# A change to a kernel

A Trainium2 kernel in raw Bass. Each change is traced through the code before it is run; then its result is given, and at the end why.

## The inputs

From the reference program:

~~~python
D_MODEL = 1024
BATCH = 1
SEQ = 512
DEPTH = 1
HEAD_DIM = 64
A_HEADS = 6
A_BRANCHES = ((128, 1), (512, 4), (2048, 16))
B_HEADS = 4
B_KEY_DIM = 32
B_VAL_DIM = 64
B_GATE_RANK = 16
B_GATE_TAU = 16.0
B_CHUNK = 16
C_HEADS = 6
C_BLOCK = 256
C_TOPK = 3
C_QCHUNK = 16
REL_BUCKETS = 32
REL_MAX_DIST = 2048
D_FF = 4 * D_MODEL
EPS = 1e-6
NEG_INF = -1e30
A_WIDTH = A_HEADS * HEAD_DIM
B_QK = B_HEADS * B_KEY_DIM
B_WIDTH = B_HEADS * B_VAL_DIM
C_WIDTH = C_HEADS * HEAD_DIM
MIX_WIDTH = A_WIDTH + B_WIDTH + C_WIDTH
IN_SIZES = (A_WIDTH, A_WIDTH, A_WIDTH, B_QK, B_QK, B_WIDTH, B_WIDTH, B_GATE_RANK, C_WIDTH, C_WIDTH, C_WIDTH)
IN_WIDTH = sum(IN_SIZES)
D_RNN = 1280
RNN_BLOCK = 64
N_RNN_BLOCKS = D_RNN // RNN_BLOCK
CONV_WIDTH = 4
LRU_C = 8.0
N_HEADS_MLA = 16
QK_NOPE = 64
QK_ROPE = 32
V_HEAD = 64
Q_LORA = 384
KV_LORA = 256
ROPE_THETA = 10000.0
Q_BLOCK = 128
D_FF_2 = 2816
FFN_CONV = 3
D_IN = D_RNN + Q_LORA + KV_LORA + QK_ROPE + 2 * D_MODEL
def setup_inputs(seed=0):
    out = dict(first_inputs(seed))
    for name, value in second_inputs(seed + 1).items():
        if name != "x":
            out[name + "_2"] = value
    return out
def setup_inputs(seed=0):
    import zlib
    import numpy as np
    out = dict(_drawn_inputs(seed))
    spreads = {}
    factors = {'norm1_w': 3.622,
     'gla_b_a': 4.137,
     'gla_norm_w': 8.0,
     'norm2_w': 3.366,
     'final_norm_w': 2.829,
     'b_ada_2': 3.409,
     'norm1_g_2': 8.0,
     'conv_b_2': 7.486,
     'b_gate_a_2': 64.0,
     'b_gate_x_2': 64.0,
     'q_norm_g_2': 8.0,
     'w_uq_2': 3.319,
     'kv_norm_g_2': 8.0,
     'norm2_g_2': 8.0,
     'ffn_conv_b_2': 33.593,
     'final_g_2': 7.708}
    for name, (base, spread) in spreads.items():
        noise = np.random.default_rng([zlib.crc32(name.encode()), seed]).standard_normal(out[name].shape)
        drawn = base * np.exp(spread * noise) if base else spread * noise
        out[name] = __import__('jax').numpy.asarray(drawn.astype(out[name].dtype))
    for name, factor in factors.items():
        out[name] = (out[name] * factor).astype(out[name].dtype)
    return out
~~~

## The kernel

This version passes the check below. Parts that the changes do not touch are left out, as marked.

~~~python
import math
from contextlib import ExitStack
import numpy as np
import concourse.bass as bass
from concourse import mybir
F32 = mybir.dt.float32
F32R = mybir.dt.float32r
I32 = mybir.dt.int32
ACT = mybir.ActivationFunctionType
ALU = mybir.AluOpType
AX_X = mybir.AxisListType.X
ds = bass.ds
P = 128
SEQ = 512
D_MODEL = 1024
KT = D_MODEL // P
TB = SEQ // P
# ... lines 18 to 20 left out
HEAD_DIM = 64
A_HEADS = C_HEADS = 6
A_BRANCHES = ((128, 1), (512, 4), (2048, 16))
B_HEADS, B_KEY, B_VAL, B_RANK, B_TAU = 4, 32, 64, 16, 16.0
REL_BUCKETS, REL_MAX_DIST = 32, 2048
A_W, C_W, B_QK, B_W = A_HEADS * HEAD_DIM, C_HEADS * HEAD_DIM, B_HEADS * B_KEY, B_HEADS * B_VAL
COL_AQ, COL_AK, COL_AV = 0, A_W, 2 * A_W
COL_B = 3 * A_W
COL_CQ = COL_B + 2 * B_QK + 2 * B_W + B_RANK
COL_CK, COL_CV = COL_CQ + C_W, COL_CQ + 2 * C_W
NB_B = 7
# ... lines 32 to 38 stand in the diff
ADA_DEEP = 4
ADA_LATE = 7
D_RNN, RNN_BLOCK, CONV_W, LRU_C = 1280, 64, 4, 8.0
RT = D_RNN // P
LOG_TERMS = tuple(range(17, 0, -2))
N_MLA, NOPE, ROPE, VH, Q_LORA, KV_LORA = 16, 64, 32, 64, 384, 256
QKD = NOPE + ROPE
# ... lines 46 to 63 left out
VEC_ROWS = []
_at = 0
for _g in VEC_GROUPS:
    VEC_ROWS.append((_at, sum(n for _, n in _g)))
# ... lines 68 to 71 left out
C_IDENT, C_STRIP = 0, P
SUM_ROWS = P // GLA_GROUP
SUM_GROUPS = SUM_ROWS // B_HEADS
C_HEADSUM = C_STRIP + SEQ
C_INVF = C_HEADSUM + 2 * SUM_ROWS - B_HEADS
C_PHASE, C_TURN, C_EPS = C_INVF + 1, C_INVF + 2, C_INVF + 3
# ... lines 78 to 91 left out
    scale = math.sqrt(HEAD_DIM)
# ... lines 93 to 101 left out
    half = ROPE // 2
# ... lines 103 to 108 left out
def repeat(eng, n, body):
    if n == 1:
        body(0)
    elif n > 1:
        with eng.Fori(0, n) as i:
            body(i)
def peeled(eng, n, body):
    body(0)
    repeat(eng, n - 1, lambda i: body(i + 1))
class Steps:
    def __init__(self, eng, sem):
        self.eng, self.sem, self.before, self.k, self.at, self.inside = eng, sem, 0, 0, 0, False
# ... lines 121 to 123 left out
        self.k, self.at, self.per, self.inside = 0, per * i, per, True
    def leave(self, rounds):
        assert self.k == self.per, (self.k, self.per)
        self.before, self.k, self.at, self.inside = self.before + self.per * rounds, 0, 0, False
    def done(self, ins):
        self.k += 1
        ins.then_inc(self.sem, 1)
        self.eng.wait_ge(self.sem, self.at + (self.before + self.k))
# ... lines 132 to 136 left out
        self.n0, self.b0, self.nb, self.ks = Phase.slots, Phase.blocks, nb, ks
        Phase.slots += nb * len(ks)
        Phase.blocks += nb * counted
    def slot(self, n):
        return (self.n0 + n) % 2
    def bank(self, b):
        return (self.b0 + b) % 2
def hybrid_stack(nc, io, out):
    Phase.slots = Phase.blocks = 0
    ctx = ExitStack()
    with ctx:
        sems = {}
        def S(name):
            if name not in sems:
                sems[name] = ctx.enter_context(nc.semaphore(name))
            return sems[name]
        top = [-(-nc.sbuf_base // 64) * 64]
        def place(name, shape, offset, dt=F32):
            return nc.alloc_sbuf_tensor_at(name, shape, dt, offset=offset)
        def size(shape):
            return 4 * int(np.prod(shape[1:]))
        def keep(name, shape, dt=F32):
# ... lines 159 to 163 left out
        actH = keep("actH", [P, KT, SEQ], F32R)
        actL_at = top[0]
        actL = keep("actL", [P, KT, SEQ], F32R)
# ... lines 167 to 171 left out
        half = keep("half", [P, TB])
# ... lines 173 to 181 left out
        T = [keep(f"T{i}", [P, SEQ]) for i in range(6)]
        R = top[0]
        END = nc.sbuf_usable_end
        ident = const[:, C_IDENT:C_IDENT + P]
        strip = const[:, C_STRIP:C_STRIP + SEQ]
        def headsum(u):
            at = C_HEADSUM + SUM_ROWS - B_HEADS * (u + 1)
            return const[:, at:at + SUM_ROWS]
        epsc = const[:, C_EPS:C_EPS + 1]
        def region(specs, start=R):
            made, at = [], start
            for name, shape, dt in specs:
                made.append(place(name, shape, at, dt))
# ... lines 195 to 209 stand in the diff
            ("wa2", [B_RANK, B_QK], F32)], R + size(bT.shape))
        UH, UL, adaacc = region([
# ... lines 212 to 231 left out
        cg, cv, act2 = region([("cg", [P, 2, SEQ], F32), ("cv", [P, 2, SEQ], F32), ("act2", [P, 2, SEQ], F32)], rest)
        yout, yrow = region([("yout", [P, 2, SEQ], F32), ("yrow", [P, TB, D_MODEL], F32)], rest)
        ps = ctx.enter_context(nc.psum_tensor("ps", [P, 8, SEQ], F32))
# ... lines 235 to 241 stand in the diff
        gOut = Phase(KT)
        gFF = [(Phase(KT, counted=False), Phase(KT, counted=False)) for _ in range(FF_GROUPS)]
# ... lines 244 to 264 left out
        s_ev = S("block_evacuated")
# ... lines 266 to 277 left out
        def landed(ph, j, i=0, per=2):
            slot = ph.slot(j)
            k = len([x for x in range(j + 1) if ph.slot(x) == slot])
            return s_raw[slot], i * (16 * loads[ph] * (per // 2)) + (slot_base[ph][slot] + 16 * loads[ph] * k)
# ... lines 282 to 301 left out
        def _(sp):
# ... lines 303 to 325 left out
            for g, names in enumerate(VEC_GROUPS):
# ... lines 327 to 329 left out
                for name, n in names:
                    if name.startswith("ffn_conv_w"):
                        src = io["ffn_conv_w_2"][int(name[-1])]
                    elif name == "conv_w_2":
                        src = io[name].rearrange("k c -> (k c)")
                    else:
                        src = io[name]
                    sp.dma_start(vrows[r:r + n, g, :], src.rearrange("(r c) -> r c", c=P)).then_inc(S("vec_loaded"), 16)
                    r += n
            for dst, src in ((onehot, io["const_onehot"]), (maskt, io["const_mask"]), (relb, io["rel_bias"]),
                             (wa2, io["gla_w_a2"])):
                sp.dma_start(dst[:], src).then_inc(S("tables_loaded"), 16)
            stream(gB, 2, 1, cols(w_in, KT, lambda i, j: COL_B + 2 * P + P * j), first=2)
            stream(gB, 2, NB_B // 2 - 2, cols(w_in, KT, lambda i, j: 2 * P * i + (COL_B + 4 * P + P * j)), first=4)
            sp.wait_ge(S("tabs_ready"), 2)
            sp.dma_start(tab_dram, tabs[:]).then_inc(S("tab_stored"), 16)
            stream(gB, 1, 1, cols(w_in, KT, lambda i, j: COL_B + P * (NB_B - 1)), first=NB_B - 1)
            sp.wait_ge(S("tab_stored"), 16)
# ... lines 348 to 350 left out
            def qk_load(c, i, j):
                slot = gQK.slot(j)
                load(gQK.n0 + c, slot, [(Wraw[slot][:], w_in[:, :, ds(P * i + bases[j], P)])])
# ... lines 354 to 391 stand in the diff
                    sp.wait_ge(S("a_logits"), 2 * TB * (p - 1))
                for e in range(2):
                    sp.dma_start(Z[:, p % 2, e, :], strip_dram[ds(2 * p + e, 1), :, :].rearrange("h p j -> (h p) j")
# ... lines 395 to 412 left out
            def ff_group(o):
                for gi in range(2):
                    for half in range(2):
                        ph = gFF[gi][half]
                        def body(q, gi=gi, half=half, ph=ph):
                            for h in range(2):
                                for j in range(2):
                                    b = 4 * q + (2 * h + j)
                                    slot = ph.slot(j)
                                    if half == 0:
                                        src = ff1[:, :, ds(P * b + (2 * KT * P * o + KT * P * gi), P)]
                                    else:
                                        src = ff2[ds(2 * o + gi, 1), :, :, ds(P * b, P)].rearrange("g p k c -> (g p) k c")
# ... lines 426 to 480 left out
            for p in range(M_PAIRS):
                slot = gHead.slot(p)
                q_even, q_odd, keys = (Wraw[slot][:, a:b, :] for a, b in ((0, QT), (QT, 2 * QT), (2 * QT, KT)))
                at = 2 * QKD * p
# ... lines 485 to 506 left out
            for t in range(TB):
                sp.wait_ge(S(f"rows_scaled{t % 2}"), t // 2 + 1)
                sp.dma_start(y_rows[:, t, :], yrow[:, t, :]).then_inc(S("stored"), 16)
            sp.wait_ge(S("stored"), 16 * TB)
        @block.gpsimd
        def _(pool):
            def low(n, slot, kts=KT):
                pool.wait_ge(s_hi, n + 1)
                nc.gpsimd.tensor_tensor(WL[slot][:, 0:kts, :], Wraw[slot][:, 0:kts, :],
                                        WH[slot][:, 0:kts, :].bitcast(F32), ALU.subtract).then_inc(s_lo, 1)
            def lows(ph, per, rounds, first=0, extra=0):
                def body(i):
                    for j in range(per):
                        low((per + extra) * i + (ph.n0 + first + j), ph.slot(first + j), ph.ks[(first + j) % len(ph.ks)])
                repeat(pool, rounds, body)
            def power(name, at=0):
                pool.wait_ge(*N(name, "mean", 1))
# ... lines 524 to 546 stand in the diff
                pool.wait_ge(S("a_recip"), TB * p + i + 1)
                nc.gpsimd.tensor_scalar(LP[:, p % 2, 0, off:off + n], LP[:, p % 2, 0, off:off + n],
# ... lines 549 to 604 left out
        def _(act):
            own = Steps(act, S("scalar_steps"))
            A = nc.scalar.activation
            def high(ph, j, n, loaded, kts=KT):
                act.wait_ge(*loaded)
                if not isinstance(n, int) or n >= 2:
                    act.wait_ge(s_mm, n - 1)
                slot = ph.slot(j)
                A(WH[slot][:, 0:kts, :], Wraw[slot][:, 0:kts, :], ACT.Copy).then_inc(s_hi, 1)
# ... lines 614 to 619 left out
            def ff_high(ph, j, o, p, at=0):
                per = FF_SLOTS
                sem, v = landed(ph, j)
# ... lines 623 to 644 left out
            for h in range(2):
                for part in range(h * X_PARTS // 2, (h + 1) * X_PARTS // 2):
                    act.wait_ge(S(f"x_loaded{part}"), 16)
# ... lines 648 to 659 left out
            act.wait_ge(s_ev, gB.b0 + NB_B)
            act.wait_ge(S("gla_zmin"), 1)
            own.done(A(T[1][:], ps[:, 2, :], ACT.Abs, bias=vec[:, VEC["gla_b_a"]:VEC["gla_b_a"] + 1]))
            own.done(A(T[1][:], T[1][:], ACT.Exp, scale=-1.0))
# ... lines 664 to 695 stand in the diff
                act.wait_ge(s_mm, gV.n0 + v + 1)
                if v >= 2:
                    act.wait_ge(S("v_turned"), v - 1)
                A(T[2 + v % 2][:], ps[:, gV.bank(v), :], ACT.Copy).then_inc(s_ev, 1)
# ... lines 700 to 712 stand in the diff
                  ).then_inc(S(pre + "_high"), 1)
            def a_exp(p, i, e):
                n, off = (i + 1) * P, i * (i + 1) // 2 * P
                act.wait_ge(S("a_logits"), 2 * TB * p + 2 * i + e + 1)
                A(LP[:, p % 2, e, off:off + n], LP[:, p % 2, e, off:off + n], ACT.Exp,
                  bias=astat[:, 0, p % 2, i, e:e + 1], scale=-1.0, accum_out=astat[:, 1, p % 2, i, e:e + 1]
                  ).then_inc(S("a_exp"), 1)
            def a_turned(p, i):
                act.wait_ge(S("a_turned"), 2 * TB * p + 2 * i + 1)
                A(PT[:, 0, 0:i + 1, i * P:(i + 1) * P],
                  ps[:, a_bank(p, i, 0), 0:(i + 1) * P].rearrange("p (k q) -> p k q", q=P), ACT.Copy
                  ).then_inc(S("a_pt0"), 1)
            def a_step(p):
                for i in range(TB):
# ... lines 727 to 736 stand in the diff
                a_step(p)
            pair_high("a", PAIRS - 1, actH)
# ... lines 739 to 754 left out
            A(nsp[:, 1, :], nsp[:, 1, :], ACT.Exp, scale=-1.0).then_inc(S("lru_exp"), 1)
# ... lines 756 to 986 left out
        def _(dve):
            own = Steps(dve, S("vector_steps"))
            V = nc.vector
            def vcol(name, k=0):
                return vec[:, VEC[name] + k:VEC[name] + k + 1]
# ... lines 992 to 1047 left out
            def low(name, k, dstL, dstH, shift):
                dve.wait_ge(*N(name, "high", k + 1))
                t = T[2 + k % 4][:]
                if shift is None:
                    V.tensor_tensor(dstL(k), t, dstH(k).bitcast(F32), ALU.subtract).then_inc(S("norm_low"), 1)
                else:
                    V.scalar_tensor_tensor(dstL(k), t, shift(k), dstH(k).bitcast(F32), ALU.add, ALU.subtract
                                           ).then_inc(S("norm_low"), 1)
# ... lines 1056 to 1058 left out
            def vectors(g, bank):
                at, n = VEC_ROWS[g]
# ... lines 1061 to 1080 left out
            dve.wait_ge(s_ev, gB.b0 + NB_B)
            own.done(V.tensor_scalar(gla_query, bT[:, 0, :], float(B_KEY ** -0.5), None, ALU.mult))
            dve.wait_ge(S("gla_z"), 1)
            V.tensor_scalar(T[0][:], ps[:, 2, :], vcol("gla_b_a"), 0.0, ALU.add, ALU.min).then_inc(S("gla_zmin"), 1)
# ... lines 1085 to 1129 stand in the diff
            dve.wait_ge(S("gla_root"), 1)
            own.done(V.reciprocal(T[0][:, 0:TB * B_HEADS], T[0][:, 0:TB * B_HEADS]))
            V.tensor_tensor(oTok[:].rearrange("p t (h v) -> p (t h) v", v=B_VAL),
                            oTok[:].rearrange("p t (h v) -> p (t h) v", v=B_VAL),
# ... lines 1134 to 1148 stand in the diff
                q = lambda t: t[:, ds(p, 1), :].rearrange("p a t -> p (a t)")
                V.tensor_tensor(q(dstL), ps[:, 7, :], q(dstH).bitcast(F32), ALU.subtract).then_inc(S(pre + "_low"), 1)
            SC_A = HEAD_DIM ** -0.5
# ... lines 1152 to 1164 left out
            def a_turned(p, i):
                dve.wait_ge(S("a_turned"), 2 * TB * p + 2 * i + 2)
                V.tensor_copy(PT[:, 1, 0:i + 1, i * P:(i + 1) * P],
                              ps[:, a_bank(p, i, 1), 0:(i + 1) * P].rearrange("p (k q) -> p k q", q=P)
                              ).then_inc(S("a_pt1"), 1)
            def a_step(p):
                if p < PAIRS:
                    dve.wait_ge(S(f"strip_loaded{p % 2}"), 32 * (p // 2 + 1))
                for i in range(TB):
# ... lines 1174 to 1181 stand in the diff
                        if p >= 1:
# ... lines 1183 to 1188 stand in the diff
                a_step(p)
            pair_low("a", PAIRS - 1, actL, actH)
            peeled(dve, KT // 2 - 1, adds(gOut, "n2"))
            adds(gOut, "n2")(KT // 2 - 1)
            dve.wait_ge(s_ev, gOut.b0 + KT)
# ... lines 1194 to 1507 left out
        def _(pe):
# ... lines 1509 to 1513 left out
            def block_product(ph, n, j, q, actin, k0, ready, evac, after=None):
                kts, last = ph.ks[q], q == len(ph.ks) - 1
                slot, bank = ph.slot(len(ph.ks) * j + q), ph.bank(j)
                pe.wait_ge(s_lo, n + 1)
                if q == 0:
                    for sem, v in evac:
                        pe.wait_ge(sem, v)
                for k in range(kts):
                    if ready is not None:
                        pe.wait_ge(*ready(k0 + k))
                    mm = three(ps[:, bank, :], WH[slot][:, k, :], WL[slot][:, k, :], actin(0, k0 + k), actin(1, k0 + k),
                               q == 0 and k == 0, last and k == kts - 1)
                    if k == kts - 1:
                        mm.then_inc(s_mm, 1)
                    if after is not None:
                        after(k)
            def free(b):
                return [(s_ev, b - 1)] if not isinstance(b, int) or b >= 2 else []
            def products(ph, per, rounds, actin, ready=None, first=0, evac=free):
                nk = len(ph.ks)
                def body(i):
                    for j in range(per):
                        k0 = 0
                        for q in range(nk):
                            block_product(ph, per * nk * i + (ph.n0 + nk * (first + j) + q), first + j, q, actin, k0,
                                          ready if j == 0 else None, evac(per * i + (ph.b0 + first + j)))
                            k0 += ph.ks[q]
                repeat(pe, rounds, body)
# ... lines 1542 to 1600 left out
            def turn_vectors(g, bank):
                n = VEC_ROWS[g][1]
                nc.tensor.transpose(ps[:, bank, 0:n], vrows[0:n, g, :], ident[0:n, 0:n]).then_inc(S("vec_transposed"), 1)
# ... lines 1604 to 1610 left out
            pe.wait_ge(S("vec_loaded"), 16 * sum(len(g) for g in VEC_GROUPS[1:]))
# ... lines 1612 to 1619 left out
            mm.then_inc(S("tabs_made"), 1)
            products(gB, 2, NB_B // 2 - 1, x_in, first=2)
# ... lines 1622 to 1650 stand in the diff
                    pe.wait_ge(S("values_turned"), v - 1)
                for t in range(TB):
                    q = slice(t * P, (t + 1) * P)
# ... lines 1654 to 1671 stand in the diff
                    pe.wait_ge(S("a_logits"), 2 * TB * p + 2 * i - 2)
                for e in range(2):
                    q = slice(HEAD_DIM * e, HEAD_DIM * (e + 1))
                    MM(ps[:, a_score_bank(i, e), 0:n], qT[q, p, i * P:(i + 1) * P], kT[q, p, 0:n], start=True, stop=True
# ... lines 1676 to 1681 stand in the diff
                        pe.wait_ge(S("a_pt1"), TB * p + i - 1)
                    if e == 1 and TB * p + i >= 1:
                        pe.wait_ge(S("a_pt0"), TB * p + i)
                    for k in range(i + 1):
# ... lines 1686 to 1715 stand in the diff
            norm_factors("n2")
            n2 = lambda k: N("n2", "low", k + 1)
# ... lines 1718 to 1946 left out
~~~

## The check

Each version is built for the chip and then run in the instruction-level simulator with its race detector on. The run must end, and the outputs must be finite and agree with the reference within bounds. A version can fail by a data race, a semaphore race, a deadlock, NaN or inf, wrong values, a read of memory that it has not written, or a refusal by the build. The simulator fills memory that was never written with NaN and refuses most reads of bytes that still belong to an earlier tile. The race detector takes semaphore waits and drains, with what follows from them, as order. Queue order serves between TensorE's matmuls and transposes, except in the row-tile case below; on another engine it does not order a compute instruction's write after an earlier compute instruction's read, whatever the distance. It also counts as data races, when nothing orders them, two engines on one PSUM bank and 32-partition quadrant, reads included; two matmuls from different row tiles of one tiling mode into one bank and quadrant; and two Pool instructions in which different Q7 cores both read or both write the same 16 partitions, the cores being counted from each operand's start partition. A wait on an engine's compute instruction covers its earlier compute instructions. Most reads of SBUF or PSUM bytes last written under another tensor's name are refused, padding included.

## Change 1, to the kernel above

~~~diff
--- before.py
+++ after.py
@@ -32,7 +32,8 @@
 PAIRS = (A_HEADS + C_HEADS) // 2
 TAB = SEQ + P
 GLA_GROUP = 4
-GLA_GROUPS = B_VAL // GLA_GROUP
+CHUNK = 32
+CHUNKS = SEQ // CHUNK
 FF_GROUPS = 4 * D_MODEL // D_MODEL
 ADA_COLS = 6 * D_MODEL // KT
 X_PARTS = 4
@@ -195,15 +196,30 @@
                 at += -(-size(shape) // 64) * 64
             assert at <= END, (at, END)
             return made
-        bT, qT, kT, Vt, oTok, oSq, Z, vb, kvp, scanned, qs = region([
+        bT, qT, kT, Vt, oTok, oSq, Z, gqk, gpre, gQp, gKc, gkTok, gvTok, gskew, gband, gbandT = region([
             ("bT", [P, NB_B, SEQ], F32), ("qT", [P, PAIRS, SEQ], F32), ("kT", [P, PAIRS, SEQ], F32),
             ("Vt", [P, PAIRS, TB, P], F32), ("oTok", [P, TB, B_W], F32),
             ("oSq", [P, TB, B_W], F32), ("Z", [P, 2, 2, SEQ], F32),
-            ("vb", [P, 2, GLA_GROUP, SEQ], F32), ("kvp", [P, GLA_GROUP, SEQ], F32), ("scanned", [P, 2, SEQ], F32),
-            ("qs", [P, 2, GLA_GROUP, SEQ], F32)])
-        vb0 = R + sum(size(t.shape) for t in (bT, qT, kT, Vt, oTok, oSq, Z))
+            ("gqk", [P, 2 * GLA_GROUP, SEQ], F32), ("gpre", [P, 3, SEQ], F32), ("gQp", [P, SEQ], F32),
+            ("gKc", [P, SEQ], F32), ("gkTok", [P, TB, P], F32), ("gvTok", [P, TB, B_W], F32),
+            ("gskew", [P, TB, B_HEADS, 2 * CHUNK], F32), ("gband", [P, TB * B_HEADS, CHUNK], F32),
+            ("gbandT", [P, TB * B_HEADS, CHUNK], F32)])
+        at_vt = R + size(bT.shape) + size(qT.shape) + size(kT.shape)
+        vb0 = at_vt + sum(size(t.shape) for t in (Vt, oTok, oSq, Z))
+        gU, gG, gS = region([(name, [P, B_VAL, CHUNKS], F32) for name in ("gU", "gG", "gS")], at_vt)
+        gE = (T[0], T[1], T[4])
+        ON_PE = {"values_turned": 0, "scores_turned": 2, "keys_turned": 3, "updates": 4, "intra": 5, "read_out": 6, "tokens_turned": 7}
+        GLA_BANKS = (2, 3, 5, 6)
+        ON_ACT = {"values_out": 0, "chunk_decay": 2, "scores_out": 3, "keys_out": 4, "updates_out": 5, "tokens_out": 9}
+        ON_DVE = {"prefixed": 0, "skewed": 1, "states": 5, "band_turned": 7}
+        def G(name, n=1):
+            for sem, steps in (("gla_on_pe", ON_PE), ("gla_on_act", ON_ACT), ("gla_on_dve", ON_DVE)):
+                if name in steps:
+                    return S(sem), steps[name] + n
+        def chunked(t):
+            return t.rearrange("p (c i) -> p c i", i=CHUNK)
         (LP,) = region([("LP", [P, 2, 2, TB * (TB + 1) // 2 * P], F32)], vb0)
-        (PT,) = region([("PT", [P, 2, TB, SEQ], F32)], vb0 + size(vb.shape) + size(kvp.shape) + size(scanned.shape))
+        (PT,) = region([("PT", [P, 2, TB, SEQ], F32)], vb0 + size(LP.shape))
         xn, vrows, onehot, maskt, relb, tabs, wa2 = region([
             ("xn", [P, TB, D_MODEL], F32), ("vrows", [P, len(VEC_GROUPS), P], F32), ("onehot", [REL_BUCKETS, TAB], F32),
             ("maskt", [2 * PAIRS, TAB], F32), ("relb", [REL_BUCKETS, 2 * PAIRS], F32), ("tabs", [2 * PAIRS, TAB], F32),
@@ -235,7 +251,7 @@
         gla_decay, gla_query = ps[:, 4, :], ps[:, 7, :]
         tab_dram = nc.dram_tensor("tab_dram", [2 * PAIRS, TAB], F32, kind="Internal").ap()
         strip_dram = nc.dram_tensor("strip_dram", [2 * PAIRS, P, SEQ], F32, kind="Internal").ap()
-        bv_dram = nc.dram_tensor("bv_dram", [B_W, SEQ], F32, kind="Internal").ap()
+        skew_dram = nc.dram_tensor("skew_dram", [P, TB * B_HEADS * 2 * CHUNK], F32, kind="Internal").ap()
         gB = Phase(NB_B)
         gQK = Phase(4 * PAIRS // 2)
         gV = Phase(PAIRS)
@@ -354,38 +370,22 @@
             def v_load(c, i, j):
                 slot = gV.slot(j)
                 load(gQK.n0 + c, slot, [(Wraw[slot][:], w_in[:, :, ds(P * i + (COL_AV, COL_CV)[j], P)])])
-            qk_load(0, 0, 0)
-            qk_load(1, 0, 1)
-            sp.wait_ge(s_ev, gB.b0 + 4)
-            sp.dma_start(bv_dram.rearrange("(k p) t -> p k t", p=P), bT[:, 2:4, :]).then_inc(S("bv_stored"), 16)
-            sp.wait_ge(S("bv_stored"), 16)
-            def gla_values(g, par):
-                if not isinstance(g, int) or g >= 2:
-                    sp.wait_ge(S("gla_scanned"), GLA_GROUP * g - GLA_GROUP)
-                for h in range(B_HEADS):
-                    src = bv_dram[ds(h * B_VAL + GLA_GROUP * g, GLA_GROUP), :].rearrange("v t -> (v t)")
-                    sp.dma_start(vb[h * B_KEY:(h + 1) * B_KEY, par, :, :].rearrange("p v t -> p (v t)"),
-                                 src.unsqueeze(0).to_broadcast([B_KEY, GLA_GROUP * SEQ])
-                                 ).then_inc(S(f"gla_values{par}"), 16)
-            gla_values(0, 0)
-            gla_values(1, 1)
-            qk_load(2, 0, 2)
-            qk_load(3, 0, 3)
-            gla_values(2, 0)
-            def qk_round(i):
-                for j in range(4):
-                    qk_load(4 * i + (4 + j), i + 1, j)
-                    gla_values(4 * i + (3 + j), (3 + j) % 2)
-            repeat(sp, 2, qk_round)
+            for c in range(4 * PAIRS // 2):
+                qk_load(c, c // 4, c % 4)
+                if c == 10:
+                    sp.wait_ge(*G("skewed", TB))
+                    sp.dma_start(skew_dram, gskew[:].rearrange("p t h x -> p (t h x)")
+                                 ).then_inc(S("gla_skew_stored"), 16)
+                    sp.wait_ge(S("gla_skew_stored"), 16)
+                    row = TB * B_HEADS * 2 * CHUNK
+                    for b in range(P // CHUNK):
+                        sp.dma_start(gband[b * CHUNK:(b + 1) * CHUNK, :, :],
+                                     bass.AP(skew_dram.tensor, b * CHUNK * row + CHUNK - 1,
+                                             [[row - 1, CHUNK], [2 * CHUNK, TB * B_HEADS], [1, CHUNK]])
+                                     ).then_inc(S("gla_band_loaded"), 16)
             qk_blocks = 4 * PAIRS // 2
-            def v_round(i):
-                for j in range(2):
-                    v_load(2 * i + (qk_blocks + j), i, j)
-                    gla_values(2 * i + (qk_blocks - 1 + j), (qk_blocks - 1 + j) % 2)
-            repeat(sp, PAIRS // 2 - 1, v_round)
-            v_load(qk_blocks + PAIRS - 2, PAIRS // 2 - 1, 0)
-            gla_values(GLA_GROUPS - 1, (GLA_GROUPS - 1) % 2)
-            v_load(qk_blocks + PAIRS - 1, PAIRS // 2 - 1, 1)
+            for v in range(PAIRS):
+                v_load(qk_blocks + v, v // 2, v % 2)
             sp.wait_ge(S("strips_stored"), 16)
             def strips(p):
                 if p >= 2:
@@ -524,23 +524,17 @@
                 nc.gpsimd.tensor_tensor(rtok[:, at + 1, :], rtok[:, at, :], half[:], ALU.pow).then_inc(S("norm_power"), 1)
             nc.gpsimd.memset(half[:], -0.5).then_inc(S("half_set"), 1)
             nc.gpsimd.memset(ones[:], 1.0).then_inc(S("ones_set"), 1)
+            nc.gpsimd.memset(gqk[:], 0.0).then_inc(S("gla_cleared"), 1)
+            nc.gpsimd.memset(gpre[:], 0.0).then_inc(S("gla_cleared"), 1)
+            nc.gpsimd.memset(gG[:], 0.0).then_inc(S("gla_cleared"), 1)
+            nc.gpsimd.memset(gskew[:], 0.0).then_inc(S("gla_cleared"), 1)
             pool.wait_ge(S("half_set"), 1)
             power("n1")
             lows(gB, 2, 1)
             lows(gB, 2, NB_B // 2 - 1, first=2)
             lows(gB, 1, 1, first=NB_B - 1)
-            def gla_products(g, par):
-                pool.wait_ge(S(f"gla_values{par}"), 32 * g + (64 - 32 * par))
-                for j in range(GLA_GROUP - par):
-                    if not isinstance(g, int) or g > 0:
-                        pool.wait_ge(S("gla_scanned"), GLA_GROUP * g + (j + 1 - GLA_GROUP))
-                    nc.gpsimd.tensor_tensor(kvp[:, j, :], bT[:, 1, :], vb[:, par, j, :], ALU.mult).then_inc(S("gla_kv"), 1)
-            lows(gQK, 2, 1)
-            def gla_round(i):
-                for j in range(2):
-                    gla_products(2 * i + j, j)
-                    low(2 * i + (gQK.n0 + 2 + j), gQK.slot(j))
-            peeled(pool, GLA_GROUPS // 2, gla_round)
+            lows(gQK, 2, 2 * PAIRS // 2)
+            lows(gV, 2, PAIRS // 2)
             lows(gOut, 2, 1)
             def a_normalize(p, i):
                 n, off = (i + 1) * P, i * (i + 1) // 2 * P
@@ -664,32 +658,68 @@
             A(T[1][:], T[1][:], ACT.Ln, bias=ones[:, 0:1]).then_inc(S("gla_log"), 1)
             act.wait_ge(S("gla_logsig"), 1)
             A(gla_decay, T[0][:], ACT.Exp, scale=1.0 / B_TAU).then_inc(S("gla_alpha"), 1)
+            act.wait_ge(S("gla_cleared"), 4)
+            A(chunked(gpre[:, 0, :])[:, :, 1:], chunked(T[0][:])[:, :, 1:], ACT.Exp, scale=1.0 / B_TAU
+              ).then_inc(S("gla_factors"), 1)
+            A(chunked(gpre[:, 1, :])[:, :, 0:1], chunked(T[0][:])[:, :, 0:1], ACT.Exp, scale=1.0 / B_TAU
+              ).then_inc(S("gla_factors"), 1)
             A(bT[:, 4:6, :], bT[:, 4:6, :], ACT.Silu).then_inc(S("gla_silu"), 1)
             act.wait_ge(S("tab_stored"), 16)
             def qk_evac(i, j):
                 act.wait_ge(s_mm, 4 * i + (gQK.n0 + j + 1))
                 A((qT, kT)[j % 2][:, ds(i + (PAIRS // 2) * (j // 2), 1), :].rearrange("p a t -> p (a t)"),
                   ps[:, gQK.bank(j), :], ACT.Copy).then_inc(s_ev, 1)
-            def qk_round(i):
-                for j in range(4):
-                    high(gQK, 2 + j, 4 * i + (gQK.n0 + 2 + j), landed(gQK, 2 + j, i, 4))
-                    qk_evac(i, j)
-            repeat(act, PAIRS // 2 - 1, qk_round)
-            last = PAIRS // 2 - 1
-            for j in range(4):
-                if j < 2:
-                    high(gQK, 2 + j, 4 * last + gQK.n0 + 2 + j, landed(gQK, 2 + j, last, 4))
+            def gla_values_out():
+                for e in range(2):
+                    act.wait_ge(*G("values_turned", e + 1))
+                    A(gvTok[:, :, e * P:(e + 1) * P], ps[:, 5 + e, :].rearrange("p (t d) -> p t d", d=P), ACT.Copy
+                      ).then_inc(S("gla_on_act"), 1)
+            def gla_chunk_decay():
+                act.wait_ge(*G("prefixed", 1))
+                A(gG[:, :, 1:], chunked(gpre[:, 2, :])[:, 1:, CHUNK - 1].unsqueeze(1).to_broadcast([P, B_VAL, CHUNKS - 1]),
+                  ACT.Copy).then_inc(S("gla_on_act"), 1)
+            def gla_scores_out():
+                act.wait_ge(S("gla_summed"), SUM_GROUPS)
+                A(T[5][:], ps[:, 2, :], ACT.Copy).then_inc(S("gla_on_act"), 1)
+            def gla_keys_out():
+                act.wait_ge(*G("keys_turned", 1))
+                A(gkTok[:].rearrange("p t d -> p (t d)"), ps[:, 5, :], ACT.Copy).then_inc(S("gla_on_act"), 1)
+            def gla_updates_out():
+                act.wait_ge(*G("updates", 1))
+                for b in range(4):
+                    A(gU[:].rearrange("p v (t b) -> p v t b", b=4)[:, :, :, b],
+                      ps[:, GLA_BANKS[b], 0:TB * B_VAL].rearrange("p (t v) -> p v t", v=B_VAL), ACT.Copy
+                      ).then_inc(S("gla_on_act"), 1)
+            def gla_tokens_out():
+                act.wait_ge(*G("read_out", 1))
+                for h in range(B_HEADS):
+                    A(oTok[:, :, h * B_VAL:(h + 1) * B_VAL],
+                      ps[:, GLA_BANKS[h], 0:TB * B_VAL].rearrange("p (t v) -> p t v", v=B_VAL), ACT.Copy
+                      ).then_inc(S("gla_on_act"), 1)
+            for n in range(2 * PAIRS):
+                if n + 2 < 2 * PAIRS:
+                    high(gQK, 2 + n % 4, gQK.n0 + n + 2, landed(gQK, 2 + n % 4, n // 4, 4))
                 else:
-                    high(gV, j - 2, gV.n0 + j - 2, landed(gV, j - 2))
-                qk_evac(last, j)
+                    high(gV, n + 2 - 2 * PAIRS, gV.n0 + n + 2 - 2 * PAIRS, landed(gV, n + 2 - 2 * PAIRS))
+                qk_evac(n // 4, n % 4)
+                if n == 0:
+                    gla_values_out()
+                if n == 1:
+                    gla_chunk_decay()
+                if n == 6:
+                    gla_scores_out()
+                if n == 7:
+                    gla_keys_out()
+                if n == 8:
+                    gla_updates_out()
+                if n == 10:
+                    gla_tokens_out()
+            act.wait_ge(S("gla_ms"), 1)
+            A(T[0][:, 0:16], T[0][:, 0:16], ACT.Sqrt, bias=epsc, scale=1.0 / B_VAL).then_inc(S("gla_root"), 1)
             def values_turned(v):
                 act.wait_ge(S("v_turned"), v + 1)
                 A(Vt[:, v // 2 + PAIRS // 2 * (v % 2), :, :].rearrange("p t d -> p (t d)"), ps[:, 5 + v % 2, :], ACT.Copy
                   ).then_inc(S("values_turned"), 1)
-            def sums_out(b):
-                act.wait_ge(S("gla_summed"), (b + 1) * GLA_GROUP * SUM_GROUPS)
-                A(T[b][:], ps[:, 2 + b, :], ACT.Copy).then_inc(S("gla_out_of_psum"), 1)
-            sums_out(0)
             for v in range(PAIRS):
                 if v + 2 < PAIRS:
                     high(gV, v + 2, gV.n0 + v + 2, landed(gV, v + 2))
@@ -700,13 +730,10 @@
                 if v:
                     values_turned(v - 1)
             values_turned(PAIRS - 1)
-            sums_out(1)
-            act.wait_ge(S("gla_ms"), 1)
-            A(T[0][:, 0:16], T[0][:, 0:16], ACT.Sqrt, bias=epsc, scale=1.0 / B_VAL).then_inc(S("gla_root"), 1)
             highs(gOut, 2, 1)
             for e in range(2):
                 act.wait_ge(S("gla_out"), e + 1)
-                A(actH[:, 2 * A_W // P + e, :], T[2 + e][:], ACT.Copy).then_inc(S("gla_high"), 1)
+                A(actH[:, 2 * A_W // P + e, :], bT[:, 4 + e, :], ACT.Copy).then_inc(S("gla_high"), 1)
             def pair_high(pre, p, dst):
                 act.wait_ge(S(pre + "_weighted"), p + 1)
                 A(dst[:, ds(p, 1), :].rearrange("p a t -> p (a t)"), ps[:, 7, :], ACT.Copy
@@ -727,10 +754,10 @@
                     if p < PAIRS:
                         a_exp(p, i, 0)
                         a_exp(p, i, 1)
-                    if p >= 2 and i == 1:
-                        pair_high("a", p - 2, actH)
                     if 1 <= i and 1 <= p:
                         a_turned(p - 1, i - 1)
+                if p >= 2:
+                    pair_high("a", p - 2, actH)
                 if p >= 1:
                     a_turned(p - 1, TB - 1)
             for p in range(PAIRS + 1):
@@ -1085,45 +1112,47 @@
             dve.wait_ge(S("gla_log"), 1)
             V.tensor_tensor(T[0][:], T[0][:], T[1][:], ALU.subtract).then_inc(S("gla_logsig"), 1)
             dve.wait_ge(S("gla_alpha"), 1)
-            def gla_last_product(g, par):
-                dve.wait_ge(S(f"gla_values{par}"), 32 * g + (64 - 32 * par))
-                dve.wait_ge(S("gla_scanned"), GLA_GROUP * g)
-                V.tensor_tensor(kvp[:, GLA_GROUP - 1, :], bT[:, 1, :], vb[:, par, GLA_GROUP - 1, :], ALU.mult
-                                ).then_inc(S("gla_kv_last"), 1)
-            def gla_scan(i, par, j):
-                g = 2 * i + par
-                if j < GLA_GROUP - par:
-                    dve.wait_ge(S("gla_kv"), (2 * GLA_GROUP - 1) * i + (GLA_GROUP * par + j + 1))
-                else:
-                    dve.wait_ge(S("gla_kv_last"), i + 1)
-                if not isinstance(g, int) or g > 0 or j >= 2:
-                    dve.wait_ge(S("gla_read"), GLA_GROUP * g + (j - 1))
-                V.tensor_tensor_scan(scanned[:, j % 2, :], gla_decay, kvp[:, j, :], 0.0, ALU.mult, ALU.add
-                                     ).then_inc(S("gla_scanned"), 1)
-            def gla_read(g, par, j):
-                dve.wait_ge(S("gla_scanned"), GLA_GROUP * g + (j + 1))
-                if not isinstance(g, int) or g >= 2:
-                    dve.wait_ge(S("gla_summed"), GLA_GROUP * g + (j + 1 - 2 * GLA_GROUP))
-                V.tensor_tensor(qs[:, par, j, :], scanned[:, j % 2, :], gla_query, ALU.mult).then_inc(S("gla_read"), 1)
-            def gla_round(i):
-                for par in range(2):
-                    g = 2 * i + par
-                    if par:
-                        gla_last_product(g, par)
-                    gla_scan(i, par, 0)
-                    gla_scan(i, par, 1)
-                    for j in range(2, GLA_GROUP):
-                        gla_read(g, par, j - 2)
-                        gla_scan(i, par, j)
-                    gla_read(g, par, GLA_GROUP - 2)
-                    gla_read(g, par, GLA_GROUP - 1)
-            peeled(dve, GLA_GROUPS // 2, gla_round)
+            dve.wait_ge(S("gla_factors"), 2)
+            own.done(V.tensor_tensor_scan(gpre[:, 2, :], gpre[:, 0, :], gpre[:, 1, :], 0.0, ALU.mult, ALU.add))
+            V.tensor_tensor(gQp[:], gpre[:, 2, :], gla_query, ALU.mult).then_inc(S("gla_on_dve"), 1)
+            def carried_keys(d):
+                return chunked(gE[d % 3][:] if d else bT[:, 1, :])
+            def gla_carry(d):
+                if d >= 2:
+                    dve.wait_ge(S("gla_carried"), d - 1)
+                if d >= 4:
+                    dve.wait_ge(S("gla_weighted"), d - 2)
+                    dve.wait_ge(S("gla_kept"), d - 2)
+                V.tensor_tensor(carried_keys(d)[:, :, d:], chunked(gla_decay)[:, :, d:], carried_keys(d - 1)[:, :, d - 1:CHUNK - 1],
+                                ALU.mult).then_inc(S("gla_carried"), 1)
+            def gla_weigh(d):
+                if d:
+                    dve.wait_ge(S("gla_carried"), d)
+                if d >= 2 * GLA_GROUP:
+                    dve.wait_ge(S("gla_summed"), d // GLA_GROUP - 1)
+                V.tensor_tensor(chunked(gqk[:, d % (2 * GLA_GROUP), :])[:, :, d:], carried_keys(d)[:, :, d:],
+                                chunked(gla_query)[:, :, d:], ALU.mult).then_inc(S("gla_weighted"), 1)
+                V.tensor_copy(chunked(gKc[:])[:, :, CHUNK - 1 - d:CHUNK - d], carried_keys(d)[:, :, CHUNK - 1:]
+                              ).then_inc(S("gla_kept"), 1)
+            gla_carry(1)
+            for d in range(CHUNK):
+                gla_weigh(d)
+                if d + 2 < CHUNK:
+                    gla_carry(d + 2)
+            dve.wait_ge(*G("scores_turned", 1))
+            for t in range(TB):
+                V.tensor_copy(gskew[:, t, :, 0:CHUNK].rearrange("p h (s g) -> p h s g", g=GLA_GROUP),
+                              ps[:, 3, t * P:(t + 1) * P].rearrange("p (g s h) -> p h s g", g=GLA_GROUP, s=SUM_GROUPS)
+                              ).then_inc(S("gla_on_dve"), 1)
+            dve.wait_ge(*G("updates_out", 4))
+            dve.wait_ge(*G("chunk_decay", 1))
             for b in range(2):
-                dve.wait_ge(S("gla_tokens"), b + 1)
-                for t in range(TB):
-                    own.done(V.tensor_copy(
-                        oTok[:, t, :].rearrange("p (h b u j) -> p b h u j", b=2, u=SUM_GROUPS, j=GLA_GROUP)[:, b],
-                        ps[:, 2 + b, t * P:(t + 1) * P].rearrange("p (j u h) -> p h u j", j=GLA_GROUP, u=SUM_GROUPS)))
+                part = lambda t: t[:, b * B_VAL // 2:(b + 1) * B_VAL // 2, :].rearrange("p v c -> p (v c)")
+                V.tensor_tensor_scan(part(gS), part(gG), part(gU), 0.0, ALU.mult, ALU.add).then_inc(S("gla_on_dve"), 1)
+            dve.wait_ge(S("gla_band_loaded"), 16 * P // CHUNK)
+            V.transpose(gbandT[:].rearrange("p g j -> p (g j)"), gband[:].rearrange("p g j -> p (g j)")
+                        ).then_inc(S("gla_on_dve"), 1)
+            dve.wait_ge(*G("tokens_out", 4))
             own.done(V.tensor_tensor(oSq[:], oTok[:], oTok[:], ALU.mult))
             V.tensor_reduce(T[0][:, 0:TB * B_HEADS], oSq[:].rearrange("p t (h v) -> p (t h) v", v=B_VAL), AX_X, ALU.add
                             ).then_inc(S("gla_ms"), 1)
@@ -1134,15 +1163,14 @@
                             T[0][:, 0:TB * B_HEADS].unsqueeze(2).to_broadcast([P, TB * B_HEADS, B_VAL]), ALU.mult
                             ).then_inc(S("gla_normed"), 1)
             for e in range(2):
-                dve.wait_ge(S("gla_turned"), e + 1)
+                dve.wait_ge(*G("tokens_turned", e + 1))
                 dve.wait_ge(S("gla_silu"), 1)
-                dve.wait_ge(S("v_turned"), PAIRS)
-                V.scalar_tensor_tensor(T[2 + e][:], ps[:, 5 + e, :], vcol("gla_norm_w", e), bT[:, 4 + e, :], ALU.mult, ALU.mult
+                V.scalar_tensor_tensor(bT[:, 4 + e, :], ps[:, 2 + e, :], vcol("gla_norm_w", e), bT[:, 4 + e, :], ALU.mult, ALU.mult
                                        ).then_inc(S("gla_out"), 1)
             for e in range(2):
                 dve.wait_ge(S("gla_high"), e + 1)
                 k = 2 * A_W // P + e
-                V.tensor_tensor(actL[:, k, :], T[2 + e][:], actH[:, k, :].bitcast(F32), ALU.subtract
+                V.tensor_tensor(actL[:, k, :], bT[:, 4 + e, :], actH[:, k, :].bitcast(F32), ALU.subtract
                                 ).then_inc(S("gla_low"), 1)
             def pair_low(pre, p, dstL, dstH):
                 dve.wait_ge(S(pre + "_high"), p + 1)
@@ -1174,8 +1202,6 @@
                     if p < PAIRS:
                         a_logits(p, i, 0)
                         a_logits(p, i, 1)
-                    if p >= 2 and i == 2:
-                        pair_low("a", p - 2, actL, actH)
                     if 1 <= i:
                         if p < PAIRS:
                             a_recips(p, i - 1)
@@ -1183,6 +1209,8 @@
                             a_turned(p - 1, i - 1)
                 if p < PAIRS:
                     a_recips(p, TB - 1)
+                if p >= 2:
+                    pair_low("a", p - 2, actL, actH)
                 if p >= 1:
                     a_turned(p - 1, TB - 1)
             for p in range(PAIRS + 1):
@@ -1622,29 +1650,82 @@
             products(gB, 1, 1, x_in, first=NB_B - 1)
             pe.wait_ge(s_ev, gB.b0 + NB_B)
             MM(ps[:, 2, :], wa2[:], bT[0:B_RANK, NB_B - 1, :], start=True, stop=True).then_inc(S("gla_z"), 1)
-            def gla_sums(g, par):
-                bank, u = 2 + g // SUM_GROUPS, g % SUM_GROUPS
+            def gla_turn_values():
+                for e in range(2):
+                    for t in range(TB):
+                        mm = nc.tensor.transpose(ps[:, 5 + e, t * P:(t + 1) * P], bT[:, 2 + e, t * P:(t + 1) * P], ident)
+                    mm.then_inc(S("gla_on_pe"), 1)
+            def gla_sum(u):
+                pe.wait_ge(S("gla_weighted"), GLA_GROUP * (u + 1))
+                for g in range(GLA_GROUP):
+                    d, rows = GLA_GROUP * u + g, SUM_ROWS * (GLA_GROUP - 1 - g)
+                    first = d if u else 0
+                    mm = MM(chunked(ps[rows:rows + SUM_ROWS, 2, :])[:, :, first:], headsum(SUM_GROUPS - 1 - u),
+                            chunked(gqk[:, d % (2 * GLA_GROUP), :])[:, :, first:], start=(u == 0), stop=(u == SUM_GROUPS - 1))
+                mm.then_inc(S("gla_summed"), 1)
+            def gla_turn_scores():
+                pe.wait_ge(*G("scores_out", 1))
+                for t in range(TB):
+                    mm = nc.tensor.transpose(ps[:, 3, t * P:(t + 1) * P], T[5][:, t * P:(t + 1) * P], ident)
+                mm.then_inc(S("gla_on_pe"), 1)
+                pe.wait_ge(S("gla_kept"), CHUNK)
+                pe.wait_ge(*G("values_out", 2))
+                for t in range(TB):
+                    mm = nc.tensor.transpose(ps[:, 5, t * P:(t + 1) * P], gKc[:, t * P:(t + 1) * P], ident)
+                mm.then_inc(S("gla_on_pe"), 1)
+            def gla_update():
+                pe.wait_ge(*G("keys_out", 1))
+                pe.wait_ge(*G("skewed", TB))
+                for c in range(CHUNKS):
+                    t, b = divmod(c, P // CHUNK)
+                    rows = slice(b * CHUNK, (b + 1) * CHUNK)
+                    for h in range(B_HEADS):
+                        k = slice(h * B_KEY, (h + 1) * B_KEY)
+                        mm = MM(ps[k, GLA_BANKS[b], t * B_VAL:(t + 1) * B_VAL], gkTok[rows, t, k],
+                                gvTok[rows, t, h * B_VAL:(h + 1) * B_VAL], start=True, stop=True)
+                mm.then_inc(S("gla_on_pe"), 1)
+            def gla_read():
+                pe.wait_ge(*G("states", 2))
+                pe.wait_ge(*G("band_turned", 1))
+                for c in range(CHUNKS):
+                    t, b = divmod(c, P // CHUNK)
+                    rows = slice(b * CHUNK, (b + 1) * CHUNK)
+                    for h in range(B_HEADS):
+                        mm = MM(ps[rows, GLA_BANKS[h], t * B_VAL:(t + 1) * B_VAL], gbandT[rows, t * B_HEADS + h, :],
+                                gvTok[rows, t, h * B_VAL:(h + 1) * B_VAL], start=(t == 0), stop=False)
+                mm.then_inc(S("gla_on_pe"), 1)
+                pe.wait_ge(*G("intra", 1))
+                for c in range(1, CHUNKS):
+                    t, b = divmod(c, P // CHUNK)
+                    rows = slice(b * CHUNK, (b + 1) * CHUNK)
+                    for h in range(B_HEADS):
+                        k = slice(h * B_KEY, (h + 1) * B_KEY)
+                        mm = MM(ps[rows, GLA_BANKS[h], t * B_VAL:(t + 1) * B_VAL], gQp[k, c * CHUNK:(c + 1) * CHUNK],
+                                gS[k, :, c - 1], start=False, stop=(t == TB - 1))
+                mm.then_inc(S("gla_on_pe"), 1)
+            def gla_turn_tokens():
+                pe.wait_ge(S("gla_normed"), 1)
+                for e in range(2):
+                    for t in range(TB):
+                        mm = nc.tensor.transpose(ps[:, 2 + e, t * P:(t + 1) * P], oTok[:, t, e * P:(e + 1) * P], ident)
+                    mm.then_inc(S("gla_on_pe"), 1)
+            def gla_between(n):
                 def after(k):
-                    if k != KT // 2:
-                        return
-                    pe.wait_ge(S("gla_read"), GLA_GROUP * g + GLA_GROUP)
-                    for j in range(GLA_GROUP):
-                        mm = MM(ps[SUM_ROWS * j:SUM_ROWS * (j + 1), bank, :], headsum(u), qs[:, par, j, :],
-                                start=(u == 0), stop=(u == SUM_GROUPS - 1))
-                    mm.then_inc(S("gla_summed"), GLA_GROUP)
+                    if n == 0 and k == 2:
+                        gla_turn_values()
+                    if 3 <= n < 7 and k in (2, 6):
+                        gla_sum(2 * (n - 3) + (k == 6))
+                    if n == 7 and k == 4:
+                        gla_turn_scores()
+                    if n == 8 and k == 4:
+                        gla_update()
+                    if n == 10 and k == 4:
+                        gla_read()
+                    if n == 12 and k == 4:
+                        gla_turn_tokens()
                 return after
-            def turn_sums(b):
-                pe.wait_ge(S("gla_out_of_psum"), b + 1)
-                for t in range(TB):
-                    mm = nc.tensor.transpose(ps[:, 2 + b, t * P:(t + 1) * P], T[b][:, t * P:(t + 1) * P], ident)
-                mm.then_inc(S("gla_tokens"), 1)
-            products(gQK, 2, 1, x_in)
-            def qk_round(i):
-                for j in range(2):
-                    block_product(gQK, 2 * i + (gQK.n0 + 2 + j), j, 0, x_in, 0, None, free(2 * i + (gQK.b0 + 2 + j)),
-                                  gla_sums(2 * i + j, j))
-            for i in range(PAIRS - 1):
-                qk_round(i)
+            for n in range(2 * PAIRS):
+                block_product(gQK, gQK.n0 + n, n, 0, x_in, 0, None, free(gQK.b0 + n), gla_between(n))
             def turn_values(v):
                 pe.wait_ge(s_ev, gV.b0 + v + 1)
                 if v >= 2:
@@ -1654,18 +1735,11 @@
                     mm = nc.tensor.transpose(ps[:, 5 + v % 2, q], T[2 + v % 2][:, q], ident)
                 mm.then_inc(S("v_turned"), 1)
             for v in range(PAIRS):
-                block_product(gV, gV.n0 + v, v, 0, x_in, 0, None, free(gV.b0 + v), gla_sums(2 * PAIRS - 2 + v, v % 2))
+                block_product(gV, gV.n0 + v, v, 0, x_in, 0, None, free(gV.b0 + v), gla_between(2 * PAIRS + v))
                 if v:
                     turn_values(v - 1)
-                if v == 1:
-                    turn_sums(0)
             turn_values(PAIRS - 1)
-            turn_sums(1)
-            pe.wait_ge(S("gla_normed"), 1)
-            for e in range(2):
-                for t in range(TB):
-                    mm = nc.tensor.transpose(ps[:, 5 + e, t * P:(t + 1) * P], oTok[:, t, e * P:(e + 1) * P], ident)
-                mm.then_inc(S("gla_turned"), 1)
+            pe.wait_ge(S("gla_out"), 2)
             def a_scores(p, i):
                 n = (i + 1) * P
                 if p > 0 or i >= 2:
@@ -1676,6 +1750,8 @@
                        ).then_inc(S("a_scored"), 1)
             def a_turn(p, i):
                 off = i * (i + 1) // 2 * P
+                if p == 0 and i == 0:
+                    pe.wait_ge(S("values_turned"), PAIRS)
                 for e in range(2):
                     pe.wait_ge(S(f"a_normed{e}"), TB * p + i + 1)
                     if e == 0 and TB * p + i >= 2:
@@ -1686,30 +1762,34 @@
                         mm = nc.tensor.transpose(ps[:, a_bank(p, i, e), k * P:(k + 1) * P],
                                                  LP[:, p % 2, e, off + k * P:off + (k + 1) * P], ident)
                     mm.then_inc(S("a_turned"), 1)
-            def a_weigh(p):
-                pe.wait_ge(S("a_pt0"), TB * (p + 1))
-                pe.wait_ge(S("a_pt1"), TB * (p + 1))
-                if p > 0:
+            def a_weigh(p, i):
+                pe.wait_ge(S("a_pt0"), TB * p + i + 1)
+                pe.wait_ge(S("a_pt1"), TB * p + i + 1)
+                if p > 0 and i == 0:
                     pe.wait_ge(S("a_low"), p)
-                for k in range(TB):
+                t = slice(i * P, (i + 1) * P)
+                for k in range(i + 1):
                     for e in range(2):
                         q = slice(HEAD_DIM * e, HEAD_DIM * (e + 1))
-                        mm = MM(ps[q, 7, k * P:SEQ], Vt[:, p, k, q], PT[:, e, k, k * P:SEQ], start=(k == 0), stop=(k == TB - 1))
-                mm.then_inc(S("a_weighted"), 1)
+                        mm = MM(ps[q, 7, t], Vt[:, p, k, q], PT[:, e, k, t], start=(k == 0), stop=(k == i))
+                if i == TB - 1:
+                    mm.then_inc(S("a_weighted"), 1)
             def a_step(p):
                 for i in range(TB):
                     if p < PAIRS:
                         a_scores(p, i)
                     if i == 1 and p >= 2:
-                        a_weigh(p - 2)
+                        a_weigh(p - 2, 0)
+                    if i >= 1 and p >= 2:
+                        a_weigh(p - 2, i)
                     if i >= 1 and p >= 1:
                         a_turn(p - 1, i - 1)
                 if p >= 1:
                     a_turn(p - 1, TB - 1)
-            pe.wait_ge(S("values_turned"), PAIRS)
             for p in range(PAIRS + 1):
                 a_step(p)
-            a_weigh(PAIRS - 1)
+            for i in range(TB):
+                a_weigh(PAIRS - 1, i)
             pair_product(gOut, gOut.n0, x_in, lambda k: (S("a_low"), k + 1) if k < PAIRS else (S("gla_low"), k + 1 - PAIRS),
                          lambda j: free(gOut.b0 + j), [*range(PAIRS, KT), *range(PAIRS)])
             products(gOut, 2, KT // 2 - 1, x_in, first=2)
~~~

### Trace

1. Hunks in order.
 - Constants: `CHUNK = 32`, `CHUNKS = 16`.
 - Regions: `vb`, `kvp`, `scanned`, `qs` go; `gqk`…`gbandT` come; `gU`, `gG`, `gS` lie on `Vt`; `PT` moves; the step tables `ON_PE`, `ON_ACT`, `ON_DVE` appear.
 - DRAM: `skew_dram` replaces `bv_dram`.
 - SP: unrolled QK and V loads, skew store and band loads at `c == 10`.
 - Pool: four memsets, plain `lows`.
 - ACT: `gpre` factors, PSUM evacuations between QK blocks, `gla_high` from `bT`, `pair_high` later.
 - DVE: prefix scan, carry/weigh over 32 distances, skew copies, state scans, block transpose; `pair_low` later.
 - PE: value turn, sums, updates, read, token turn inside blocks; `a_weigh` per query block; two waits moved.

2. Layout. The old tail was 16384+8192+4096+16384 = 45056 bytes. The new one is 16384+6144+2048+2048+2048+4096+4096+2048+2048 = 40960. `LP` is 20480 and `PT` 16384, ending at 36864. `gU`, `gG`, `gS` are 4096 each, exactly `Vt`'s 12288. Space is no problem.

3. Does the early `gG` memset hit the `xn` group? That group starts at `qT`; `gG` starts 24576+4096 = 28672 after it. `xn` 16384, three 2560-byte tables, `relb` 64, `wa2` 512 give 24640 plus 512 per vector group, so up to seven groups fit below `gG`. `VEC_GROUPS` is left out; its groups hold up to 128 rows and the visible vectors suggest about four. `gU` may lie on `tabs` and `wa2`, but ACT writes it after `tab_stored` and after the PE products that follow `gla_z`. The start of `UH`, `UL` is left out.

4. Arithmetic of the factors. `gpre[0]` is alpha except zero at chunk starts; `gpre[1]` is alpha only there. The scan gives the inclusive in-chunk product. ACT waits `gla_cleared` 4 before writing over the memsets, and DVE waits `gla_factors` 2, so DVE also follows the `gqk` and `gskew` memsets.

5. Carry buffers: `d % 3` over `T[0], T[1], T[4]`. d=1 writes `T[1]`, last read by the logsig op, which ACT waited on before `gla_alpha`. d=3 writes `T[0]`, whose ACT reads end with `gla_factors`. d=4 overwrites K_1: it waits carried 3 (covers carry 2's read), weighted 2 and kept 2 (covers weigh 1 and copy 1). d=31 likewise waits carried 30, weighted 29, kept 29. Each read starts at d-1, just where that tensor was written. Same-engine hazards are all behind semaphores.

6. `gqk` ring of eight: d=8 waits summed 1, which is u=0; d=31 waits 6, u=5, which held d=23. PE `gla_sum(u)` waits weighted 4(u+1). For u=0 whole chunks are read, so positions below d must be zero: the memset gives that. Later sums read from `first = d`, so the stale low positions are never used. Each g writes its own quadrant of bank 2, with `start` on u=0 only; full-height products have a single row tile.

7. Index reversal. `headsum(7-u)` puts head h at row 4(7-u)+h, and the quadrant is 3-g. After the turn, `gskew` position is 4(7-u)+(3-g) = 31-d. The band load reads x = 31-i+j, hence d = i-j; for j>i, x is 32 to 62, the memset zeros. The last offset in a row is 960+31 = 991, below 1024. The transpose swaps each 32×32 block, as the Trainium skill describes the VectorE path, so `gbandT` is keys by queries. The four loads give 64, equal to `16 * P // CHUNK`. The values are right.

8. `gKc` column 31-d is K_d at position 31, the key decayed to the chunk end. `gU[c]` uses c = 4t+b, which matches `"p v (t b)"`. `gG` column 0 is the memset zero, so the scan restarts for every v. The read takes `gS[k, :, c-1]` with `gQp`. All correct.

9. Row tiles on PE. The updates put row tile b in bank `GLA_BANKS[b]`: one row tile per bank. Intra products put row tile b in bank h, quadrant b: one again. The carry-in products put row tile h into that same bank and quadrant. Would these race? `pe.wait_ge(*G("intra", 1))` means `gla_on_pe` 6, the increment on the last intra product, and it covers earlier ones. That orders them.

10. Accumulation. Intra starts only at t=0; the Trainium skill's PSUM page says `first_mm` clears the bits of the bank in written quadrants, so t=1..3 find clear bits and overwrite. The later carry-in adds; c=0 has no carry-in. Had `start` been set for every t, the bits of earlier columns would have been lost before the carry-in; it is not.

11. Counters. PE: values 2, scores 3, keys 4, updates 5, intra 6, read 7, tokens 9. ACT: 2, 3, 4, 5, then 9 and 13. DVE: 1, 5, 7, 8. Program orders match. Each counter has one engine, so no foreign increment meets a wait.

12. Bank reuse. Updates wait `keys_out` (banks 2, 5, 6 read) and `skewed` (bank 3). Intra waits `states`, after `updates_out`. Tokens in 2 and 3 wait `gla_normed`, after `tokens_out`. Value turns in 5 and 6 wait `s_ev` of a V block, after ACT's `tokens_out`. The first turn at n=0 follows `tabs_ready`, since SP loads the last B block only after it; the earlier vector-turn banks are left out.

13. Deadlock. PE block 7 needs `scores_out` (ACT n=6) and `gla_kept` 32, needing summed 6. Block 8 needs `keys_out`, which only needs block 7. SP issues load 10 before waiting for `skewed`, so ACT's `high` for 10 is fed. Block 10 needs the band: SP waits on nothing later than block 7's turn. Block 12 needs `gla_root`, ACT after block 11. No cycle.

14. `gla_high` overwrites `actH` planes 6 and 7, still read by V products? ACT first runs `values_turned(PAIRS - 1)`, whose wait is PE's turn after all V products. `gla_low` follows ACT. `Vt` overwrites the `gS` group only after `read_out`.

15. Pair attention. `a_weigh(p-2, i)` reads column block i for k≤i, all written by the turn copies. In step p PE weighs i=0 and 1 before `a_turn(p-1, 0)`, weighs 2 before turn 1 and 3 before turn 2, so ACT and DVE overwrite `PT` only behind those reads. `a_low` ≥ p before the first product guards bank 7. `pair_high` after the loop waits for i=3's product, which of that step's ACT and DVE work needs only the loop-internal part.

16. The moved `values_turned` wait: do scores use banks 5 or 6? The bank functions are left out. The waits in `a_turn` fit a ring of three and those in `a_scores` a ring of four; with bank 7 apart, the new wait fits turns on 4 to 6. `gla_out` 2 frees 2 and 3.

17. `LP` and `PT` cover dead `gqk`…`gskew`: all their PE readers precede `a_scores`, and the skew DMA precedes the band wait. No fault stands. The riskiest access is the carry-in product from another row tile, closed by the `intra` wait. The forecast is a pass, with residual doubt in the hidden region and bank functions.

Verdict before the run: it passes the check (chance of passing: 82 in 100).

### Result

The version passed the check. It also gave the right result on a Trainium2 chip.

## Why change 1 passed

A near version failed with a data race:

~~~text
PsumBankConflict: PSUM bank conflict (core 0): PE WRITE(ps) and the earlier PE WRITE(ps) both use PSUM bank 5, partitions 0-31, and nothing orders them: the earlier instruction is PE instruction #484 and engine PE is only synchronized with PE instructions through #468. PSUM collision: two Tensor Engine matmuls from different row tiles (stationary operands at SBUF partitions 0 and 32, tiling mode 32x32) write the same PSUM bank quadrant (partitions 0-31 and 0-31) without ordering. The PE array runs different row tiles of one tiling mode concurrently; on trn2 this is NRT error 1004 (PSUM_COLLISION) at 4 or more fp32 columns per matmul and silently wrong sums at 1-2 columns.
[cut]
~~~

From that version to this one (the hunks that bear on the fault; 3 others are left out):

~~~diff
--- before.py
+++ after.py
@@ -209,6 +209,7 @@
         gU, gG, gS = region([(name, [P, B_VAL, CHUNKS], F32) for name in ("gU", "gG", "gS")], at_vt)
         gE = (T[0], T[1], T[4])
-        ON_PE = {"values_turned": 0, "scores_turned": 2, "keys_turned": 3, "updates": 4, "read_out": 5, "tokens_turned": 6}
-        ON_ACT = {"values_out": 0, "chunk_decay": 2, "scores_out": 3, "keys_out": 4, "updates_out": 5, "tokens_out": 7}
+        ON_PE = {"values_turned": 0, "scores_turned": 2, "keys_turned": 3, "updates": 4, "intra": 5, "read_out": 6, "tokens_turned": 7}
+        GLA_BANKS = (2, 3, 5, 6)
+        ON_ACT = {"values_out": 0, "chunk_decay": 2, "scores_out": 3, "keys_out": 4, "updates_out": 5, "tokens_out": 9}
         ON_DVE = {"prefixed": 0, "skewed": 1, "states": 5, "band_turned": 7}
         def G(name, n=1):
@@ -1674,9 +1676,11 @@
             def gla_update():
                 pe.wait_ge(*G("keys_out", 1))
+                pe.wait_ge(*G("skewed", TB))
                 for c in range(CHUNKS):
-                    t, rows, at = c * CHUNK // P, slice(c * CHUNK % P, c * CHUNK % P + CHUNK), c % (CHUNKS // 2) * B_VAL
+                    t, b = divmod(c, P // CHUNK)
+                    rows = slice(b * CHUNK, (b + 1) * CHUNK)
                     for h in range(B_HEADS):
                         k = slice(h * B_KEY, (h + 1) * B_KEY)
-                        mm = MM(ps[k, 5 + c // (CHUNKS // 2), at:at + B_VAL], gkTok[rows, t, k],
+                        mm = MM(ps[k, GLA_BANKS[b], t * B_VAL:(t + 1) * B_VAL], gkTok[rows, t, k],
                                 gvTok[rows, t, h * B_VAL:(h + 1) * B_VAL], start=True, stop=True)
                 mm.then_inc(S("gla_on_pe"), 1)
@@ -1685,13 +1689,18 @@
                 pe.wait_ge(*G("band_turned", 1))
                 for c in range(CHUNKS):
-                    t, rows = c * CHUNK // P, slice(c * CHUNK % P, c * CHUNK % P + CHUNK)
+                    t, b = divmod(c, P // CHUNK)
+                    rows = slice(b * CHUNK, (b + 1) * CHUNK)
                     for h in range(B_HEADS):
-                        at = t % 2 * B_W + h * B_VAL
-                        o = ps[rows, 2 + t // 2, at:at + B_VAL]
-                        mm = MM(o, gbandT[rows, t * B_HEADS + h, :], gvTok[rows, t, h * B_VAL:(h + 1) * B_VAL],
-                                start=True, stop=(c == 0))
-                        if c:
-                            k = slice(h * B_KEY, (h + 1) * B_KEY)
-                            mm = MM(o, gQp[k, c * CHUNK:(c + 1) * CHUNK], gS[k, :, c - 1], start=False, stop=True)
+                        mm = MM(ps[rows, GLA_BANKS[h], t * B_VAL:(t + 1) * B_VAL], gbandT[rows, t * B_HEADS + h, :],
+                                gvTok[rows, t, h * B_VAL:(h + 1) * B_VAL], start=(t == 0), stop=False)
+                mm.then_inc(S("gla_on_pe"), 1)
+                pe.wait_ge(*G("intra", 1))
+                for c in range(1, CHUNKS):
+                    t, b = divmod(c, P // CHUNK)
+                    rows = slice(b * CHUNK, (b + 1) * CHUNK)
+                    for h in range(B_HEADS):
+                        k = slice(h * B_KEY, (h + 1) * B_KEY)
+                        mm = MM(ps[rows, GLA_BANKS[h], t * B_VAL:(t + 1) * B_VAL], gQp[k, c * CHUNK:(c + 1) * CHUNK],
+                                gS[k, :, c - 1], start=False, stop=(t == TB - 1))
                 mm.then_inc(S("gla_on_pe"), 1)
             def gla_turn_tokens():
~~~

The easiest break is PSUM under 32-row products. `gla_update` takes its stationary `gkTok[rows, t, k]` from row tile b, and head h fixes the output quadrant.

The near version wrote `ps[k, 5 + c // (CHUNKS // 2), ...]`. Chunks 0 and 1 of head 0 there used stationary rows from partitions 0 and 32, yet both wrote bank 5, partitions 0-31, at different columns. The message names exactly that bank, quadrant and pair of start partitions, and says PE was synchronized only through #468. The pair is likely those two chunks, or later ones of the same rows.

Here `GLA_BANKS[b]` gives each row tile its own bank, so no two row tiles meet in the update.

The read-out had the same hazard: the near version's intra and carry-in products of one output came from row tiles b and h. Now intra products put row tile b in quadrant b of bank h, and the carry-in's row tile h enters those quadrants only after `pe.wait_ge(*G("intra", 1))`. `start=(t == 0)` keeps earlier columns' sums from losing their bits.

The rule comes from the message, the check, and the Trainium skill's PSUM page: different row tiles of one tiling mode may not write one bank and quadrant at once, and software must order them.

The trace in hindsight. The forecast was right. Step 9 decided it, naming the one-row-tile layout of the updates and the `intra` wait; step 10 covered the accumulation bits. One number is false: step 7's "The last offset in a row is 960+31 = 991". 991 is only where the last group's run begins for i=0; with j=31 it ends at 960+62 = 1022, still below 1024. Steps 3, 12 and 16 rested in part on left-out lines (`VEC_GROUPS` and the `UH` region, the vector-turn banks, the attention bank functions). The pass shows no fault there for this build; the chip run gave the right result.

To carry over. When products are cut into 32-row tiles, list for each PSUM bank and quadrant which stationary start partitions write it; where two differ, look for separate banks or a semaphore wait or drain between them, since queue order does not serve across row tiles of one tiling mode.
